# A change to a kernel

A Trainium2 kernel in raw Bass. Each change is traced through the code before it is run; then its result is given, and at the end why.

## The inputs

From the reference program:

~~~python
D_MODEL = 1024
BATCH = 1
SEQ = 256
DEPTH = 2
POOL_WINDOWS = (2, 4, 8, 16)
POOL_GROUPS = len(POOL_WINDOWS)
POOL_GROUP_DIM = D_MODEL // POOL_GROUPS
POOL_WIDTH = POOL_GROUPS * POOL_GROUP_DIM
ATTN_GROUPS = ((128, 1), (512, 4), (2048, 16))
HEADS_PER_GROUP = 4
N_HEADS = HEADS_PER_GROUP * len(ATTN_GROUPS)
HEAD_DIM = D_MODEL // 8
ATTN_WIDTH = N_HEADS * HEAD_DIM
ATTN_OUT = HEADS_PER_GROUP * HEAD_DIM
Q_BLOCK = 64
NEG_INF = -1e30
N_BUCKETS = 32
MAX_DISTANCE = 1024
D_FF = ((8 * D_MODEL // 3 + 255) // 256) * 256
CONV_WIDTH = 3
EPS = 1e-6
SPLITS = [int(s) for s in np.cumsum([POOL_WIDTH, ATTN_WIDTH, ATTN_WIDTH, ATTN_WIDTH, D_MODEL])]
IN_WIDTH = POOL_WIDTH + 3 * ATTN_WIDTH + 2 * D_MODEL
N_EVEN = (DEPTH + 1) // 2
N_ODD = DEPTH // 2
HGRN_DIM = D_MODEL // 2
HGRN_HEAD_DIM = 128
HGRN_HEADS = HGRN_DIM // HGRN_HEAD_DIM
HGRN_CHUNK = 64
S5_DIM = D_MODEL - HGRN_DIM
S5_GROUP = 16
S5_GROUPS = S5_DIM // S5_GROUP
S5_STATE = 64
S5_DT_MIN = 1e-3
def setup_inputs(seed=0):
    out = dict(first_inputs(seed))
    for name, value in second_inputs(seed + 1).items():
        if name != "x":
            out[name + "_2"] = value
    return out
def setup_inputs(seed=0):
    import zlib
    import numpy as np
    out = dict(_drawn_inputs(seed))
    spreads = {}
    factors = {'pool_scale': 2.943,
     'conv_b': 5.437,
     'norm_mix_g_2': 2.71,
     'norm_ffn_g_2': 2.87,
     'final_norm_g_2': 8.29,
     'hgrn_norm_g_2': 6.321,
     's5_a_re_2': 64.0,
     's5_a_im_2': 32.088,
     's5_log_dt_2': 31.768,
     's5_b_re_2': 43.904,
     's5_b_im_2': 45.08,
     's5_c_re_2': 44.056,
     's5_c_im_2': 44.656,
     's5_b_glu_2': 8.0,
     'mla_q_norm_g_2': 8.0,
     'mla_kv_norm_g_2': 8.0,
     'ffn_conv_b_2': 4.167}
    for name, (base, spread) in spreads.items():
        noise = np.random.default_rng([zlib.crc32(name.encode()), seed]).standard_normal(out[name].shape)
        drawn = base * np.exp(spread * noise) if base else spread * noise
        out[name] = __import__('jax').numpy.asarray(drawn.astype(out[name].dtype))
    for name, factor in factors.items():
        out[name] = (out[name] * factor).astype(out[name].dtype)
    return out
~~~

## The kernel

This version passes the check below. Parts that the changes do not touch are left out, as marked.

~~~python
from contextlib import ExitStack
import concourse.bass as bass
from concourse import mybir
import numpy as np
F32 = mybir.dt.float32
F32R = mybir.dt.float32r
I32 = mybir.dt.int32
ACT = mybir.ActivationFunctionType
ALU = mybir.AluOpType
AX = mybir.AxisListType
P = 128
S = 256
ST = S // P
D = 1024
DC = D // P
DH = 128
SLOTS = 4
# ... lines 18 to 28 left out
CLASS = 4
NC = S // CLASS
PADT = 8
# ... lines 32 to 36 left out
BANK = 512
# ... lines 38 to 44 left out
MH = 8
# ... lines 46 to 61 left out
def make_plan():
# ... lines 63 to 94 left out
    uq = [Block("uq", 0, 384, 3, ftiles(384, 3, 3), 2) for _ in range(4)]
    uk = [Block("uk", 0, 512, 2, ftiles(512, 2), 2) for _ in range(2)]
    uv = [Block("uv", 0, 512, 2, ttiles(512, 2), 2) for _ in range(2)]
# ... lines 98 to 100 left out
    out, last, bank = 0, [0] * 8, 0
    for b in plan:
        b.freed = 0
        if b.start and b.banks:
            free = (0, 2, 6) if b.halves else {1: (0, 1, 2), 2: (0, 2), 4: (0,)}[b.banks]
            bank = min(free, key=lambda k: max(last[k:k + b.banks])) if b.fixed is None else b.fixed
            b.freed = max(last[bank:bank + b.banks])
        bank = bank if b.fixed is None else b.fixed
        b.bank = bank
# ... lines 110 to 115 left out
PLAN = make_plan()
# ... lines 117 to 123 left out
def at(kind, j, n=0):
    return [i for i, b in enumerate(PLAN) if b.kind == kind and b.n == n][j]
BETWEEN = {0: ("uq", 2), 1: ("uv", 1), 2: ("uq", 3)}
# ... lines 127 to 137 left out
CCOL, NCONST = {}, 0
# ... lines 139 to 141 left out
class Side:
    def __init__(self, eng, own):
        self.eng, self.own, self.given, self.taken, self.last = eng, own, {}, {}, None
    def give(self, ins, sem=None):
        sem = sem or self.own
        ins.then_inc(sem, 1)
        self.given[sem.name] = self.given.get(sem.name, 0) + 1
        self.last = (sem, self.given[sem.name])
        return ins
    def take(self, sem, events=1):
        self.taken[sem.name] = self.taken.get(sem.name, 0) + events
        self.eng.wait_ge(sem, self.taken[sem.name])
    def settle(self):
        self.eng.wait_ge(*self.last)
def two_blocks_kernel(nc, a):
    ctx = ExitStack()
    with ctx:
        base = [(nc.sbuf_base + 31) // 32 * 32]
        def region(size):
            at = base[0]
            base[0] += size
            return at
        def tile(name, at, shape, dt=F32):
            return nc.alloc_sbuf_tensor_at(name, shape, dt, offset=at)
        K = 1024
# ... lines 167 to 176 left out
        tmp = tile("tmp", at_tmp, [P, DC, S])
# ... lines 178 to 182 left out
        rstd = tile("rstd", region(2080), [P, 2 * S + 2])
        gg = tile("gg", region(32), [P, DC])
        cos_r = tile("cos_r", region(K), [P, 1, S])
        sin_r = tile("sin_r", region(K), [P, 1, S])
# ... lines 187 to 189 left out
        bm = tile("bm", r_bm, [P, ST, SLOTS, S + 2 * NC])
        qt = tile("qt", r_hid, [P, HEADS, S])
        kt = tile("kt", r_hid + 12 * K, [P, HEADS, S])
        va = tile("va", r_hid + 24 * K, [P, ST, SLOTS * DH])
# ... lines 194 to 233 left out
        c6 = tile("c6", r_hid, [P, 6, S])
        qn = tile("qn", r_hid + 6 * K, [P, MH, S])
        rx = tile("rx", r_hid + 14 * K, [P, 4, S])
        kn = tile("kn", r_hid + 18 * K, [P, MH, S])
        v3 = tile("v3", r_hid + 26 * K, [P, ST, MH * DH])
        qr = tile("qr", r_hid + 34 * K, [P, 4, S])
# ... lines 240 to 257 left out
        tab_dram = nc.dram_tensor("bias_table", (SLOTS, P, CLASS * 2 * NC), F32, kind="Internal").ap()
        ctab_dram = nc.dram_tensor("class_table", (2 * SLOTS, P, 2 * NC), F32, kind="Internal").ap()
# ... lines 260 to 262 left out
        G = ctx.enter_context(nc.psum_tensor("gemm", [P, 4 * BANK], F32))
        A = ctx.enter_context(nc.psum_tensor("aux", [P, 4 * BANK], F32))
        ident = cst[:, CCOL["ident"]:CCOL["ident"] + P]
        rotate = cst[:, CCOL["rotate"]:CCOL["rotate"] + P]
        causal = cst[:, CCOL["causal"]:CCOL["causal"] + P]
        freq = cst[:, CCOL["freq"]:CCOL["freq"] + 1]
        ccausal = cst[:, CCOL["chunk_causal"]:CCOL["chunk_causal"] + CH].bitcast(I32)
        eps = small[:, 0:1]
        fbase, fslope, hbglu = small[:, 4:8], small[:, 8:12], small[:, 12:16]
        lbt = small[:, 16:28]
        mx, nm, sums, rs = small[:, 28:29], small[:, 29:30], small[:, 30:31], small[:, 31:32]
        m_mx, m_nm, m_sums, m_rs = ([small[:, 48 + 4 * n + 2 * k:50 + 4 * n + 2 * k] for k in range(2)] for n in range(4))
        def vec(name, c):
            return par[:, COL[name] + c:COL[name] + c + 1]
# ... lines 277 to 282 stand in the diff
        def by_class(x):
            return x.rearrange("p (m c) -> p c m", c=CLASS)
        def by_place(x):
            return x.rearrange("p (c m) -> p m c", c=CLASS)
        def in_fours(x):
            return x.rearrange("p (m c) -> p m c", c=CLASS)
        def inv_count(g):
            return cst[:, CCOL["inv_count"] + g * S:CCOL["inv_count"] + (g + 1) * S]
        def sem(name):
            return ctx.enter_context(nc.semaphore(name))
        par_in, cst_in = sem("par_in"), sem("cst_in")
# ... lines 294 to 303 left out
        read_out = sem("read_out")
# ... lines 305 to 320 left out
        conv_mid, conv_done, act_ready, act_scaled, y_hi, y_ready = (
            sem("conv_mid"), sem("conv_done"), sem("act_ready"), sem("act_scaled"), sem("y_hi"), sem("y_ready"))
        low_ready, x_scaled, gated_ready = sem("low_ready"), sem("x_scaled"), sem("gated_ready")
# ... lines 324 to 342 left out
        rot_ready, rope_ready = sem("rot_ready"), sem("rope_ready")
        final_ready = sem("final_ready")
        block = ctx.enter_context(nc.Block())
        N = len(PLAN)
        @block.sync
        def _(sp):
            def load(dst, src, s):
                sp.dma_start(dst, src).then_inc(s, 16)
# ... lines 351 to 364 left out
            def weights(i):
                b = PLAN[i]
# ... lines 367 to 384 left out
            def load_bias(c):
# ... lines 386 to 390 left out
                for k in range(CLASS):
                    at = (k - c) % CLASS * n + NC - (k < c)
                    src = bass.AP(tab_dram.tensor, at, [[CLASS * n - 1, NC], [P * CLASS * n, SLOTS], [1, NC]])
                    load(bm[rows, q, :, k * NC:(k + 1) * NC], src, bm_in)
                for k in range(2):
                    g = (k + c) % 2
                    src = bass.AP(ctab_dram.tensor, g * SLOTS * P * n + NC, [[n - 1, NC], [P * n, SLOTS], [1, NC]])
                    load(bm[rows, q, :, S + k * NC:S + (k + 1) * NC], src, bm_in)
# ... lines 399 to 426 left out
        def _(pe):
            me = Side(pe, None)
            def gemm(i, hi, lo, chunks_at=(), dst=G, middle=False):
# ... lines 430 to 436 left out
                if b.freed:
                    pe.wait_ge(read_out, b.freed)
# ... lines 439 to 445 left out
                for part in parts:
                    if i < 2 and part[0] == 2:
                        pe.wait_ge(w_lo_ready, i + 1)
                    for at, (off, kind, pairs, c0, n, t) in enumerate(b.tiles):
                        o = (b.bank * BANK if b.banks else 0) + off
                        for k in part:
# ... lines 452 to 465 left out
                            for m, (lhs, rhs) in enumerate(two):
                                mm = pe.matmul(out, lhs, rhs, start=fresh and m == 0, stop=end and m == 2,
                                               skip_group_check=True)
# ... lines 469 to 471 left out
            def gemm_halves(i, both, chunks_at=(), middle=False):
# ... lines 473 to 476 left out
                if b.freed:
                    pe.wait_ge(read_out, b.freed)
                todo = dict(chunks_at)
                dst, mm = out_banks(b), None
# ... lines 481 to 483 left out
                for part in parts:
                    for at, (off, _, pairs, c0, n, _) in enumerate(b.tiles):
                        for k in part:
# ... lines 487 to 492 left out
                            for m, (out, lhs, rhs) in enumerate((half, wide) if end else (wide, half)):
                                mm = pe.matmul(out, lhs, rhs, start=fresh and m == 0, stop=end and m == 1,
                                               skip_group_check=True)
# ... lines 496 to 498 left out
            def mean_square(chunks, outs):
                me.take(sq_ready)
                mm = None
                for cs, o in zip(chunks, outs):
                    for k, c in enumerate(cs):
                        mm = pe.matmul(A[:, o:o + S], ones[:, :], tmp[:, c, :], start=k == 0, stop=k == len(cs) - 1,
                                       skip_group_check=True)
# ... lines 506 to 524 left out
            def ffn(n, between=()):
# ... lines 526 to 532 left out
                for j in range(12):
                    wait = {0: {0: (y_ready, 4)}, 1: {8: (y_ready, 4)}, 2: {16: (y_ready, 3)}}.get(j, ())
# ... lines 535 to 537 left out
            def scores(u):
                s, q = divmod(u, ST)
                me.take(scores_read) if u else None
                mm = pe.matmul(A[:, 0:S], qt[:, s, q * P:(q + 1) * P], kt[:, s, :], start=True, stop=True,
                               skip_group_check=True)
                for k in range(2):
                    for r in range(2):
                        hd, o, n = SLOTS * (1 + (k + r) % 2) + s, S + k * NC, slice((2 * q + r) * NC, (2 * q + r + 1) * NC)
                        mm = pe.matmul(A[r * NC:(r + 1) * NC, o:o + NC], qt[:, hd, n], kt[:, hd, n], start=True, stop=True,
                                       skip_group_check=True)
# ... lines 548 to 566 left out
            def table(k):
# ... lines 568 to 570 left out
                for at, hd in enumerate(range(SLOTS, HEADS) if k else range(SLOTS)):
                    o = (CLASS + at // SLOTS) * 2 * NC if k else 0
                    mm = pe.matmul(A[:, at * n:(at + 1) * n], relw[:, hd, :], hot[:, o:o + n], start=True, stop=True,
                                   skip_group_check=True)
                me.give(mm, tab_ready)
            def mixer(layer):
                i = first("v", layer)
                for j in range(18):
# ... lines 579 to 587 left out
                    if layer == 0 and j in (3, 5):
                        if j == 3:
                            pe.wait_ge(hot_ready, 1)
                            me.take(relb_ready)
                            pe.wait_ge(read_out, PLAN[i + 1].out)
# ... lines 593 to 622 left out
            def s5_within(g):
                if g == 0:
# ... lines 625 to 627 left out
                    pe.matmul(A[:, 0:BANK], ident, s5_d.rearrange("p g d n -> p (g d n)"), start=True, stop=False,
                              skip_group_check=True)
                m = None
                for d in range(T5):
                    o = (4 * g + d) * 32
                    for part in range(2):
                        for q in range(4):
                            m = pe.matmul(A[32 * q:32 * q + 32, o:o + 32], s5_v[:, part, g, T5 - 1 - d, q, :],
                                          s5_bc[:, part, 4 * g + q, :], start=False, stop=part == 1,
                                          skip_group_check=True, tile_position=(0, 32 * q))
# ... lines 638 to 655 left out
            v24 = v2.rearrange("p (t n) -> p t n", t=ST)
            def s5_state_inputs():
                m = None
                for g in range(4):
                    for part in range(2):
                        o = (2 * g + part) * NK
                        for c in range(T5):
                            for q in range(4):
                                rows = slice(32 * q, 32 * q + 32)
                                m = pe.matmul(A[:, q * BANK + o:q * BANK + o + NK], s5_w[rows, part, g, c, :],
                                              up[rows, g, c, :], start=c == 0, stop=c == T5 - 1,
                                              skip_group_check=True, tile_position=(32 * q, 0))
                me.give(m, bu_ready)
            def s5_from_inputs():
                me.take(bu_read)
                for g in range(4):
                    for d in range(T5):
                        pe.matmul(A[:, g * S + d * NK:(g + 1) * S], s5_k[:, g, d, :, :], up[:, g, 0:T5 - d, :],
                                  start=g % 2 == 0 and d == 0, stop=False, skip_group_check=True)
            def s5_from_states(groups):
# ... lines 676 to 679 left out
                for g in groups:
                    for c in range(T5):
                        o = g * S + c * NK
                        for part in range(2):
                            for q in range(4):
                                m = pe.matmul(A[32 * q:32 * q + 32, o + 1:o + NK], s5_cw[:, part, 4 * g + q, c, :],
                                              s5_t[2 * part][:, 4 * g + q, 0:NK - 1], start=False, stop=part == 1,
                                              skip_group_check=True, tile_position=(0, 32 * q))
                if 3 in groups:
                    me.give(m, ys_ready)
            def chunk_scores():
                me.take(qd_ready)
                m = None
                for c in range(4):
                    for n in range(4):
                        r, o = CH * (n % 2), 3 * BANK + (2 * c + n // 2) * CH
                        m = pe.matmul(G[r:r + CH, o:o + CH], k4[:, c, n * CH:(n + 1) * CH],
                                      q4[:, c, n * CH:(n + 1) * CH], start=True, stop=True, skip_group_check=True)
                me.give(m, att_ready)
                for c in range(4):
                    for t in range(ST):
# ... lines 701 to 703 left out
            def chunk_state(n):
                if n == 0:
                    me.take(ket_ready)
                    pe.wait_ge(read_out, PLAN[first("ei") + 1].out)
# ... lines 708 to 710 left out
                for c in range(4):
                    m = pe.matmul(A[:, o + c * P:o + (c + 1) * P], ket[r:r + CH, 2 * c + t, :],
                                  v24[r:r + CH, t, c * P:(c + 1) * P], start=True, stop=True, skip_group_check=True)
                me.give(m, ds_ready)
            def chunk_outputs():
                me.take(st_ready, 2)
                m = None
                for c in range(4):
                    for t in range(ST):
                        o = c * S + t * P
                        m = pe.matmul(A[:, o:o + P], v24[:, t, c * P:(c + 1) * P], am[:, 2 * c + t, :],
                                      start=True, stop=False, skip_group_check=True)
                        for n in range(2 * t, 2 * t + 2):
                            if n:
                                oo = o + (n % 2) * CH
                                m = pe.matmul(A[:, oo:oo + CH], st[:, n - 1, c, :], q4[:, c, n * CH:(n + 1) * CH],
                                              start=False, stop=n % 2 == 1, skip_group_check=True)
                    if c % 2:
                        me.give(m, o_ready)
            def heads_squared():
                me.take(sq_ready)
                m = None
                for c in range(4):
                    m = pe.matmul(A[32 * c:32 * c + 32, 2 * BANK:2 * BANK + S], ones[:, 0:32], tmp[:, c, :],
                                  start=True, stop=True, skip_group_check=True, tile_position=(0, 32 * c))
                me.give(m, ms_ready)
            def spread_heads():
# ... lines 738 to 740 left out
                for c in range(4):
                    rows = slice(32 * c, 32 * c + 32)
                    m = pe.matmul(A[:, c * BANK:c * BANK + S], smask[rows, 0:P], dd[rows, 0:S],
                                  start=True, stop=True, skip_group_check=True, tile_position=(32 * c, 0))
# ... lines 745 to 751 left out
            sums_of_squares(sq2[0], 1, bank=1, ready=ms2_ready)
# ... lines 753 to 755 left out
            token_columns(G[:, 3 * BANK:3 * BANK + S])
# ... lines 757 to 776 left out
            gemm(ie + 2, xb_hi, xb_lo, {0: (x_ready, 1)}, middle=True)
            gemm(ie + 3, xb_hi, xb_lo, middle=True)
            ffn(2)
            def latent_sums(cs, o, tokens=None):
                me.take(sq_ready)
                m = None
                for c in cs:
                    m = pe.matmul(A[:, o:o + S], ones[:, :], sqm[:, c, :], start=c == cs[0], stop=c == cs[-1],
                                  skip_group_check=True)
                for t in range(ST if tokens is not None else 0):
                    for c in cs:
# ... lines 788 to 800 stand in the diff
                    norm()
                if j == 1:
                    latent_sums((0, 1), S, 2 * S)
# ... lines 804 to 817 stand in the diff
                b0 = (hd % 2) * BANK
                m = None
                for q in range(ST):
                    nk = (q + 1) * P
                    o = A[:, b0 + q * P:b0 + q * P + nk]
                    pe.matmul(o, qn[:, hd, q * P:(q + 1) * P], kn[:, hd, 0:nk], start=True, stop=False,
                              skip_group_check=True)
                    m = pe.matmul(o, qr[:, hd // 2, q * P:(q + 1) * P], kr[:, hd % 2, 0:nk], start=False,
                                  stop=True, skip_group_check=True)
                me.give(m, scores_ready)
            heads_before = me.taken.get(pv_read.name, 0)
            def head_read(hd):
                pe.wait_ge(pv_read, heads_before + hd + 1)
            def mo_chunk(c):
                head_read(c)
                for i in (first("mo"), first("mo") + 1):
                    b = PLAN[i]
                    wh = w_hi[i % SPL][:, 0:b.used].rearrange("p (c n) -> p c n", c=DC)
                    wl = w_lo[i % RAW][:, 0:b.used].rearrange("p (c n) -> p c n", c=DC)
                    if c == 0:
                        pe.wait_ge(w_lo_ready, i + 1)
                        pe.wait_ge(read_out, b.freed)
                    for t in range(2):
                        o, n = b.bank * BANK + t * S, slice(t * P, (t + 1) * P)
                        two = ((wh[:, c, n], x_hi[:, c, :]), (wh[:, c, n], x_lo[:, c, :]), (wl[:, c, n], x_hi[:, c, :]))
                        for m, (lhs, rhs) in enumerate(two):
                            mm = pe.matmul(G[:, o:o + S], lhs, rhs, start=c == 0 and t == 0 and m == 0,
                                           stop=c == DC - 1 and m == 2, skip_group_check=True)
# ... lines 846 to 848 left out
            for j in range(MH + 2):
                if j in (1, 5):
                    me.take(rope_ready)
                if j == 2:
                    turned_q(2)
                if j + 1 < MH:
                    m_scores(j + 1)
                if j == 0:
                    turned_q(1)
                if j in BETWEEN:
                    gemm(at(*BETWEEN[j]), xb_hi, xb_lo)
                for c in SHARES.get(j, ()):
                    mo_chunk(c)
                if j == 4:
                    head_read(1)
                    turned_q(3)
                if j >= 2:
# ... lines 866 to 869 left out
                    if hd == 0:
                        me.take(rope_ready)
                    if hd == 4:
                        pe.wait_ge(read_out, PLAN[at("uv", 1)].out)
                    o = 3 * BANK
                    pe.matmul(A[:, o:o + S], v3[:, 0, hd * DH:(hd + 1) * DH], pm[:, 0:S], start=True, stop=False,
                              skip_group_check=True)
                    mm = pe.matmul(A[:, o + P:o + S], v3[:, 1, hd * DH:(hd + 1) * DH], pm[:, S:S + P], start=False,
                                   stop=True, skip_group_check=True)
# ... lines 879 to 891 left out
            for c in (0, 1, 6, 7):
                if c >= 6:
                    me.take(sq_ready)
                mm = pe.matmul(A[:, 0:S], ones[:, :], tmp[:, c, :], start=c == 0, stop=c == 7, skip_group_check=True)
            me.give(mm, ms_ready)
        @block.scalar
        def _(act):
            me = Side(act, act_own)
            def split(i):
                if i >= N:
                    return
                n = PLAN[i].used
# ... lines 904 to 906 left out
                me.give(act.activation(w_hi[i % SPL][:, 0:n], raw[i % RAW][:, 0:n], ACT.Copy), w_hi_ready)
# ... lines 908 to 912 left out
            def hi(dst, src, scale=1.0):
                me.take(x_f32)
                me.give(act.activation(dst, src, ACT.Copy, scale=scale), x_hi_ready)
            def root(outs):
                me.take(ms_ready)
                for k, (dst, off, width, count_) in enumerate(outs):
                    ins = act.activation(dst, A[:, off:off + width], ACT.Sqrt, bias=eps, scale=1.0 / count_)
                me.give(ins, rms_ready)
            def feed(j, g, xh=x_hi, x=h, sq=tmp, classes=False):
                for c in (2 * j, 2 * j + 1):
                    out, src = (by_place(xh[:, c, :]), in_fours(x[:, c, :])) if classes else (xh[:, c, :], x[:, c, :])
                    ins = act.activation(out, src, ACT.Copy, scale=g(c))
# ... lines 925 to 928 left out
            def feed_after(i, g, xh=x_hi, step=1, then=lambda k: None, classes=False, fed=lambda j: None):
                for j in range(4):
# ... lines 931 to 933 left out
                    act.wait_ge(read_out, PLAN[i + step * j + step - 1].out)
# ... lines 935 to 938 left out
            def psum(i):
                act.wait_ge(mm_done, i + 1)
                return out_banks(PLAN[i])
            def ffn(n, then, xh=x_hi):
# ... lines 943 to 946 left out
                def low_half(k):
                    me.give(act.activation(low[:, k % 2, :, :], halves_of(psum(i + k))[1], ACT.Copy), low_ready)
                def y_half(j):
                    me.take(gated_ready)
                    me.give(act.activation(yh[:, 2 * j:2 * j + 2, :], cv[:, j % 2, :, :], ACT.Copy), y_hi)
# ... lines 952 to 1066 left out
            def setup_table(k):
                me.take(tab_ready)
                t = ctab.rearrange("p h n -> p (h n)") if k else tab.rearrange("p h r n -> p (h r n)")
                me.give(act.activation(t, A[:, 0:(2 if k else 4) * BANK], ACT.Copy), tab_copied)
# ... lines 1071 to 1074 left out
            def s5_turned(k):
                b = k - 1
                if 0 <= b < 8:
                    me.take(w_psum)
                    me.give(act.activation(s5_w[:, b % 2, b // 2, :, :].rearrange("p c n -> p (c n)"),
                                           A[:, BANK:2 * BANK], ACT.Copy), w_kept)
# ... lines 1081 to 1094 left out
            me.give(act.activation(rstd[:, 0:S], rstd[:, 0:S], ACT.Sqrt, bias=eps, scale=1.0 / D), rms_ready)
            for c in range(DC):
                ins = act.activation(h[:, c, :], h[:, c, :], ACT.Copy, scale=vec("norm_f", c))
            me.give(ins, h_normed)
            split_next(i + 1)
            def forget(j):
# ... lines 1101 to 1110 left out
                me.give(act.activation(key[:, j * BANK:(j + 1) * BANK], f, ACT.Copy, bias=1.0, scale=-1.0))
# ... lines 1112 to 1132 left out
            me.give(act.activation(ket.rearrange("p k n -> p (k n)"), A[:, 2 * BANK:4 * BANK], ACT.Copy), ket_ready)
            me.take(ys_ready)
            me.give(act.activation(tmp[:, 4:8, :].rearrange("p g (n c) -> p g n c", c=T5),
                                   A[:, 0:2 * BANK].rearrange("p (g c n) -> p g n c", g=4, c=T5), ACT.Gelu_apprx_tanh))
            me.settle()
            me.give(act.activation(xb_hi[:, 4:8, :], tmp[:, 4:8, :], ACT.Copy), x_hi_ready)
# ... lines 1139 to 1141 left out
            p = psum(ig)
# ... lines 1143 to 1146 left out
            hi(xb_hi[:, 4:8, :], tmp[:, 4:8, :], 0.5)
            for j in range(2):
                me.take(o_ready)
                ins = act.activation(tmp[:, 2 * j:2 * j + 2, :].rearrange("p c s -> p (c s)"),
# ... lines 1151 to 1154 left out
            for c in range(4):
                ins = act.activation(key[:, c * S:(c + 1) * S], A[:, c * S:(c + 1) * S], ACT.Copy, scale=vec("hgrn_g", c))
            me.give(ins, o_scaled)
            ie = first("eo")
            hi(xb_hi[:, 0:4, :], tmp[:, 0:4, :])
            split_next(ie)
            split_next(ie + 1)
            def feed_pair(j):
                if j % 2:
                    act.wait_ge(read_out, PLAN[ie + 2 + j // 2].out)
# ... lines 1165 to 1176 left out
            root([(rstd[:, 0:S], 0, S, D)])
            def latents(j, cs, name, c0):
                act.wait_ge(read_out, PLAN[i + j].out)
                for c in cs:
                    ins = act.activation(xb_hi[:, c, :], c6[:, c, :], ACT.Copy, scale=vec(name, c - c0))
                me.give(ins, x_hi_ready)
                k = cs[0] if cs[0] < 2 else cs[0] - 1
                return act.activation(sqm[:, k:k + len(cs), :], c6[:, cs[0]:cs[-1] + 1, :], ACT.Square)
# ... lines 1185 to 1187 left out
            root([(rstd[:, S:2 * S + 2], S, S + 2, 256)])
            me.give(latents(2, (4, 5), "q_g", 3), sq_ready)
            split_next(i + 2)
            split_next(at("uk", 0))
            root([(rstd[:, 0:S], 2 * BANK, S, 384)])
            for k in (at("uv", 0), at("uq", 0), at("uk", 1), at("uq", 1)):
                split_next(k)
            for j in range(MH + 2):
                if 1 <= j <= MH:
                    l, k = lm[:, (j - 1) % 2, :, :].rearrange("p k n -> p (k n)"), (j - 1) % 2
                    me.take(rs_ready)
                    act.activation(l[:, 0:P], l[:, 0:P], ACT.Copy, scale=m_rs[k][:, 0:1])
                    me.give(act.activation(l[:, P:3 * P], l[:, P:3 * P], ACT.Copy, scale=m_rs[k][:, 1:2]), prob_ready)
                if j < MH:
                    me.take(lg_ready)
                    l = lm[:, j % 2, :, :].rearrange("p k n -> p (k n)")
                    act.activation(l[:, 0:P], l[:, 0:P], ACT.Exp, bias=m_nm[j % 2][:, 0:1],
# ... lines 1205 to 1210 stand in the diff
                    me.take(pv_ready)
                    me.give(act.activation(x_hi[:, j - 2, :], A[:, 3 * BANK:3 * BANK + S], ACT.Copy), pv_hi)
                if 1 <= j <= MH:
                    me.take(tr_ready)
                    me.give(act.activation(pm[:, :], A[:, 2 * BANK:2 * BANK + 3 * P], ACT.Copy), pt_ready)
            i = first("mo")
            split_next(i)
            for j in range(4):
                act.wait_ge(read_out, PLAN[i + j].out)
                feed(j, named("ffn.1"), xb_hi)
                if j:
                    split_next(i + j)
            def scaled_by(j):
                for c in (2 * j, 2 * j + 1):
                    ins = act.activation(scaled[:, c, :], h[:, c, :], ACT.Copy, scale=vec("final", c))
                me.give(ins, scaled_ready)
            def squares(i):
                for j in range(3):
                    split_all(i + 3 * j, 3)
                    act.wait_ge(read_out, PLAN[i + 3 * j + 2].out)
                    me.give(act.activation(tmp[:, 2 * j:2 * j + 2, :], h[:, 2 * j:2 * j + 2, :], ACT.Square), pair_squared)
                    scaled_by(j)
                me.give(act.activation(small[:, 47:48], small[:, 0:1], ACT.Sqrt))
                for c in (6, 7):
                    me.take(last_added)
                    me.give(act.activation(tmp[:, c, :], h[:, c, :], ACT.Square), sq_ready)
            ffn(3, squares)
            root([(rstd[:, 0:S], 0, S, D)])
            scaled_by(3)
        @block.vector
        def _(v):
            me = Side(v, dve_own)
            def split(i):
                if i >= N:
                    return
                n = PLAN[i].used
# ... lines 1247 to 1252 left out
            def lo(dst, src, hi_, scale=1.0):
                me.take(x_hi_ready)
                me.give(v.scalar_tensor_tensor(out=dst, in0=src, scalar=scale, in1=hi_.bitcast(F32), op0=ALU.mult,
                                               op1=ALU.subtract), x_ready)
            def psum(i):
                v.wait_ge(mm_done, i + 1)
                return out_banks(PLAN[i])
            def feed(j, g, xh=x_hi, xl=x_lo, x=h, classes=False):
                me.take(x_hi_ready)
                for c in (2 * j, 2 * j + 1):
                    out, src, high = xl[:, c, :], x[:, c, :], xh[:, c, :].bitcast(F32)
                    if classes:
                        out, src, high = by_place(out), in_fours(src), by_place(high)
                    ins = v.scalar_tensor_tensor(out=out, in0=src, scalar=g(c), in1=high, op0=ALU.mult, op1=ALU.subtract)
# ... lines 1267 to 1269 left out
            def add_last(i):
                b, j = PLAN[i], 3
# ... lines 1272 to 1294 left out
            def root(width=S):
                me.take(rms_ready)
                me.give(v.reciprocal(rstd[:, 0:width], rstd[:, 0:width]), rstd_ready)
                me.settle()
            def by_token(dst, i, chunks=2, r=0):
                scale = rstd[:, r:r + S].rearrange("p (o s) -> p o s", o=1).to_broadcast([P, chunks, S])
                me.give(v.tensor_tensor(dst, scale, psum(i)[:, 0:chunks * S].rearrange("p (c s) -> p c s", c=chunks),
                                        ALU.mult), read_out)
            def add_h(i, j):
                hh = h[:, 2 * j:2 * j + 2, :]
                if PLAN[i].halves:
                    first_half, second_half = halves_of(psum(i))
                    me.give(v.tensor_tensor(hh, hh, first_half, ALU.add))
                    me.settle()
                    me.give(v.tensor_tensor(hh, hh, second_half, ALU.add), read_out)
                else:
                    p = psum(i)
                    if PLAN[i].kind == "wo":
# ... lines 1313 to 1316 left out
                    me.give(v.tensor_tensor(hh, hh, p, ALU.add), read_out)
            def add_halves(out, i, lows):
                first_half, _ = halves_of(psum(i))
                me.take(low_ready)
                me.give(v.tensor_tensor(out, lows, first_half, ALU.add), read_out)
            def ffn(n, g, xh=x_hi, xl=x_lo, then=lambda k: None, classes=False):
# ... lines 1323 to 1325 left out
                for j in range(PAIRS):
# ... lines 1327 to 1331 left out
                    scale = rstd[:, 0:S].rearrange("p (o s) -> p o s", o=1).to_broadcast([P, 2, S])
# ... lines 1333 to 1373 left out
            def class_values(p, g):
                for c in range(CLASS):
                    t, r = divmod(c, 2)
                    src, dst = (slice(k * NC, (k + 1) * NC) for k in (r, r if g == 1 else 1 - r))
# ... lines 1378 to 1522 left out
            def setup_angles():
# ... lines 1524 to 1535 left out
                src = theta
                for c in (C1, C2, C3):
# ... lines 1538 to 1540 left out
                    src = red
# ... lines 1542 to 1603 left out
            def queries(j):
                by_token(qb[:, j * BANK:(j + 1) * BANK].rearrange("p (c s) -> p c s", c=2), i + 4 + j)
            v24 = v2.rearrange("p (t n) -> p t n", t=ST)
            def values(j):
# ... lines 1608 to 1654 left out
            def s5_rotate_back():
                extra = tmp[:, 4:8, :].rearrange("p c s -> p (c s)")
# ... lines 1657 to 1676 left out
            queries(0)
# ... lines 1678 to 1680 left out
            queries(1)
# ... lines 1682 to 1691 left out
            me.give(v.tensor_copy(rstd[:, S:S + 2], G[:, 3 * BANK:3 * BANK + S].rearrange("p (t n) -> p t n", t=ST)[:, :, 0]))
            me.settle()
            values(0)
# ... lines 1695 to 1699 left out
            values(1)
# ... lines 1701 to 1704 left out
            att = G[:, 3 * BANK:4 * BANK].rearrange("p (k n) -> p k n", n=CH)
# ... lines 1706 to 1713 left out
            lo(xb_lo[:, 4:8, :], tmp[:, 4:8, :], xb_hi[:, 4:8, :])
# ... lines 1715 to 1720 left out
            z = tmp[:, 4:8, :].rearrange("p c s -> p (c s)")
            gated(z, z_second[:, :], z, x_f32)
            me.settle()
            me.give(v.tensor_copy(small[:, 46:47], small[:, 0:1]), read_out)
            lo(xb_lo[:, 4:8, :], tmp[:, 4:8, :], xb_hi[:, 4:8, :], 0.5)
# ... lines 1726 to 1735 left out
            me.give(v.tensor_tensor(tmp[:, 0:4, :], key.rearrange("p (c s) -> p c s", c=4),
                                    A.rearrange("p (c n) -> p c n", c=4)[:, :, 0:S], ALU.mult), x_f32)
            lo(xb_lo[:, 0:4, :], tmp[:, 0:4, :], xb_hi[:, 0:4, :])
# ... lines 1739 to 1741 left out
            def add_pair(j):
                b = PLAN[ie + 2 + j // 2]
# ... lines 1744 to 1748 left out
                me.give(v.tensor_tensor(hh, hh, out_banks(b)[:, (j % 2) * BANK:(j % 2 + 1) * BANK], ALU.add),
                        read_out if j % 2 else h_added)
# ... lines 1751 to 1760 left out
            def latents(j, cs, name, c0):
                by_token(c6[:, 2 * j:2 * j + 2, :], i + j)
# ... lines 1763 to 1765 left out
                for c in cs:
                    ins = v.scalar_tensor_tensor(out=xb_lo[:, c, :], in0=c6[:, c, :], scalar=vec(name, c - c0),
                                                 in1=xb_hi[:, c, :].bitcast(F32), op0=ALU.mult, op1=ALU.subtract)
                me.give(ins, x_ready)
            def inverse(a0, a1):
                me.take(rms_ready)
                me.give(v.reciprocal(rstd[:, a0:a1], rstd[:, a0:a1]))
                me.settle()
            def keys(j):
                p = psum(at("uk", j))
                me.give(v.tensor_tensor(kn[:, 4 * j:4 * j + 4, :],
                                        rstd[:, S:2 * S].rearrange("p (o s) -> p o s", o=1).to_broadcast([P, 4, S]),
                                        p.rearrange("p (c s) -> p c s", c=4), ALU.mult), read_out)
            def values(j):
                p = psum(at("uv", j))
                for t in range(ST):
                    ins = v.tensor_scalar(v3[:, t, j * 512:(j + 1) * 512], p[:, t * BANK:(t + 1) * BANK],
                                          rstd[:, 2 * S + t:2 * S + t + 1], None, ALU.mult)
                me.give(ins, read_out)
            def queries(j):
                p = psum(at("uq", j))
                v.tensor_tensor(qn[:, 2 * j:2 * j + 2, :],
# ... lines 1788 to 1807 stand in the diff
            inverse(S, 2 * S + 2)
            latents(2, (4, 5), "q_g", 3)
            keys(0)
            split_next(at("uk", 0))
            values(0)
            inverse(0, S)
            queries(0)
            split_next(at("uv", 0))
            rope_k()
            rope_q(0)
            split_next(at("uq", 0))
            keys(1)
            queries(1)
            split_next(at("uk", 1))
            split_next(at("uq", 1))
# ... lines 1823 to 1829 left out
                ps = A[:, k * BANK:k * BANK + 3 * P].rearrange("p (k n) -> p k n", k=3)
                v.tensor_scalar(l[:, 1, :], ps[:, 1, :], scale, None, ALU.mult)
                me.give(v.scalar_tensor_tensor(out=l[:, 0:3:2, :], in0=ps[:, 0:3:2, :], scalar=scale, in1=cz,
                                               op0=ALU.mult, op1=ALU.add), scores_read)
                me.settle()
                lf = l.rearrange("p k n -> p (k n)")
                v.tensor_reduce(m_mx[k][:, 0:1], lf[:, 0:P], AX.X, ALU.max)
                me.give(v.tensor_reduce(m_mx[k][:, 1:2], lf[:, P:3 * P], AX.X, ALU.max))
                me.settle()
                me.give(v.tensor_scalar(m_nm[k], m_mx[k], -1.0, None, ALU.mult), lg_ready)
            def m_soft_b(j):
# ... lines 1841 to 1847 stand in the diff
                if j < MH:
                    m_soft_a(j)
                if j in (0, 2, 4):
                    rope_q(1 + j // 2)
                if j - 1 in BETWEEN:
                    kind, k = BETWEEN[j - 1]
                    filled[kind](k)
                if j in (2, 3, 6):
                    split_next(at(*BETWEEN[min(j - 2, 2)]))
                if j >= 2:
                    me.take(pv_hi)
# ... lines 1859 to 1875 left out
            scale = rstd[:, 0:S].rearrange("p (o s) -> p o s", o=1).to_broadcast([P, 2, S])
            for j in range(4):
                me.take(scaled_ready)
                cs = slice(2 * j, 2 * j + 2)
                me.give(v.tensor_tensor(tmp[:, cs, :], scaled[:, cs, :], scale, ALU.mult), final_ready)
        @block.gpsimd
        def _(g):
# ... lines 1883 to 1886 left out
            def sum_squares(between=(), pairs=4):
                me.take(pair_squared)
                for j in range(1, pairs):
# ... lines 1890 to 1892 left out
                    tt(tmp[:, 0:2, :], tmp[:, 0:2, :], tmp[:, 2 * j:2 * j + 2, :], ALU.add, sums_ready if j == pairs - 1 else None)
# ... lines 1894 to 1982 left out
            def ffn(n, between=()):
                i = first("up_a", n)
                scale = rstd[:, 0:S].rearrange("p (o s) -> p o s", o=1).to_broadcast([P, 2, S])
# ... lines 1986 to 1995 left out
            for layer in range(2):
# ... lines 1997 to 2007 left out
                for j in range(4):
                    g.wait_ge(read_out, PLAN[first("u", layer) + j].out)
                    src, length = ub[:, 2 * j:2 * j + 2, :], S + 2 * PADT
                    for k in range(j + 1):
                        step = 1 << k
                        length -= step
                        dst = pool_w[k % 2]
# ... lines 2015 to 2017 left out
                        src = dst
# ... lines 2019 to 2039 left out
            g.wait_ge(read_out, PLAN[first("down", 1) + 11].out)
# ... lines 2041 to 2069 left out
def _constants():
    p = np.arange(P)
    rotate = np.zeros((P, P), np.float32)
# ... lines 2073 to 2101 left out
def _weights(a):
# ... lines 2103 to 2107 left out
    uq = a["mla_w_uq_2"][0].reshape(384, MH, 192)
# ... lines 2109 to 2198 left out
~~~

## The check

Each version is built for the chip and then run in the instruction-level simulator with its race detector on. The run must end, and the outputs must be finite and agree with the reference within bounds. A version can fail by a data race, a semaphore race, a deadlock, NaN or inf, wrong values, a read of memory that it has not written, or a refusal by the build. The simulator fills memory that was never written with NaN and refuses most reads of bytes that still belong to an earlier tile. The race detector takes semaphore waits and drains, with what follows from them, as order. Queue order serves between TensorE's matmuls and transposes, except in the row-tile case below; on another engine it does not order a compute instruction's write after an earlier compute instruction's read, whatever the distance. It also counts as data races, when nothing orders them, two engines on one PSUM bank and 32-partition quadrant, reads included; two matmuls from different row tiles of one tiling mode into one bank and quadrant; and two Pool instructions in which different Q7 cores both read or both write the same 16 partitions, the cores being counted from each operand's start partition. A wait on an engine's compute instruction covers its earlier compute instructions. Most reads of SBUF or PSUM bytes last written under another tensor's name are refused, padding included.

## Change 1, to the kernel above

~~~diff
--- before.py
+++ after.py
@@ -277,6 +277,9 @@
         def out_banks(b):
             at = (b.bank % 4) * BANK
             return (G if b.bank < 4 else A)[:, at:at + b.banks * BANK]
+        def turned_at(j=None):
+            bank, o = {0: (A, 2 * BANK), 3: (G, 3 * BANK + S)}.get(j, (A, 3 * BANK + S))
+            return bank[:, o:o + S]
         def halves_of(p):
             p = p.rearrange("p (c q s) -> p c q s", c=2, q=2)
             return p[:, :, 0, :], p[:, :, 1, :]
@@ -788,13 +791,11 @@
                         m = pe.matmul(A[:, tokens + t:tokens + t + 1], sqm[:, c, t * P:(t + 1) * P], ones[:, 0:1],
                                       start=c == cs[0], stop=c == cs[-1], skip_group_check=True)
                 me.give(m, ms_ready)
-            TURNED = 3 * BANK + S
-            def turned(src, dst=A):
-                me.give(pe.matmul(dst[:, TURNED:TURNED + S], rotate, src, start=True, stop=True, skip_group_check=True),
-                        rot_ready)
+            def turned(src, dst):
+                me.give(pe.matmul(dst, rotate, src, start=True, stop=True, skip_group_check=True), rot_ready)
             def turned_q(j):
                 pe.wait_ge(read_out, PLAN[at("uq", j)].out)
-                turned(rx[:, j, :], G if j == 3 else A)
+                turned(rx[:, j, :], turned_at(j))
             for j in range(3):
                 gemm(first("mp") + j, x_hi, x_lo, BY_PAIR if j == 0 else ())
                 if j == 0:
@@ -804,14 +805,13 @@
             gemm(at("uk", 0), xb_hi, xb_lo, {0: (x_ready, 1)})
             latent_sums((2, 3, 4), 2 * BANK)
             pe.wait_ge(read_out, PLAN[first("mp") + 1].out)
-            turned(c6[:, 2, :])
+            turned(c6[:, 2, :], turned_at())
             gemm(at("uv", 0), xb_hi, xb_lo)
             gemm(at("uq", 0), xb_hi, xb_lo, {3: (x_ready, 1), 4: (x_ready, 1)})
             gemm(at("uk", 1), xb_hi, xb_lo)
+            turned_q(0)
             gemm(at("uq", 1), xb_hi, xb_lo)
-            me.take(rope_ready)
-            turned_q(0)
-            me.take(rope_ready)
+            me.take(rope_ready, 2)
             def m_scores(hd):
                 if hd >= 2:
                     me.take(scores_read)
@@ -1205,6 +1205,13 @@
                                    accum_out=m_sums[j % 2][:, 0:1])
                     me.give(act.activation(l[:, P:3 * P], l[:, P:3 * P], ACT.Exp, bias=m_nm[j % 2][:, 1:2],
                                            accum_out=m_sums[j % 2][:, 1:2]), exp_ready)
+                if BETWEEN.get(j - 1) == ("uv", 1):
+                    p = psum(at("uv", 1))
+                    act.wait_ge(read_out, PLAN[at("uv", 1)].out - 1)
+                    for t in range(ST):
+                        ins = act.activation(v3[:, t, 512:1024], p[:, t * BANK:(t + 1) * BANK], ACT.Copy,
+                                             scale=rstd[:, 2 * S + t:2 * S + t + 1])
+                    me.give(ins, read_out)
                 if j - 1 in BETWEEN:
                     split_next(at(*BETWEEN[j - 1]))
                 if j >= 2:
@@ -1788,20 +1795,19 @@
                                 rstd[:, 0:S].rearrange("p (o s) -> p o s", o=1).to_broadcast([P, 2, S]),
                                 p[:, 0:2 * S].rearrange("p (c s) -> p c s", c=2), ALU.mult)
                 me.give(v.tensor_tensor(rx[:, j, :], rstd[:, 0:S], p[:, 2 * S:3 * S], ALU.mult), read_out)
-            TURNED = 3 * BANK + S
-            def rope(turned, src, keep, at=A):
+            def rope(turned, src, keep, at):
                 me.settle()
                 me.give(v.tensor_tensor(keep, src, cos_r[:, 0, :], ALU.mult))
                 me.take(rot_ready)
-                me.give(v.tensor_tensor(turned, sin_r[:, 0, :], at[:, TURNED:TURNED + S], ALU.mult))
+                me.give(v.tensor_tensor(turned, sin_r[:, 0, :], at, ALU.mult))
                 me.settle()
             def rope_k():
-                rope(tmp[:, 5, :], c6[:, 2, :], tmp[:, 4, :])
+                rope(tmp[:, 5, :], c6[:, 2, :], tmp[:, 4, :], turned_at())
                 me.take(kr_zero)
                 v.tensor_tensor(kr[0:64, 0, :], tmp[0:64, 5, :], tmp[0:64, 4, :], ALU.add)
                 me.give(v.tensor_tensor(kr[64:P, 1, :], tmp[64:P, 5, :], tmp[64:P, 4, :], ALU.add), rope_ready)
             def rope_q(j):
-                rope(qr[:, j, :], rx[:, j, :], tmp[:, j, :], G if j == 3 else A)
+                rope(qr[:, j, :], rx[:, j, :], tmp[:, j, :], turned_at(j))
                 me.give(v.tensor_tensor(qr[:, j, :], qr[:, j, :], tmp[:, j, :], ALU.add), rope_ready)
             latents(0, (0, 1), "kv_g", 0)
             latents(1, (3,), "q_g", 3)
@@ -1841,7 +1847,9 @@
                 k = j % 2
                 me.take(exp_ready)
                 me.give(v.reciprocal(m_rs[k], m_sums[k]), rs_ready)
-            filled = {"uq": queries, "uv": values}
+            def values_read(j):
+                v.wait_ge(read_out, PLAN[at("uv", j)].out)
+            filled = {"uq": queries, "uv": values_read}
             for j in range(MH + 2):
                 if 1 <= j <= MH:
                     m_soft_b(j - 1)
~~~

### Trace

**Step 1. The hunks in order.**
- `turned_at(j)` is new. It gives `A[:, 2*BANK:2*BANK+S]` for j=0, `G[:, 3*BANK+S:4*BANK]` for j=3, and `A[:, 3*BANK+S:4*BANK]` otherwise.
- On PE, `turned(src, dst)` takes its destination from `turned_at`.
- On PE, `turned_q(0)` moves between gemm uk1 and gemm uq1. Two separate takes of `rope_ready` become `take(rope_ready, 2)`.
- On ACT, in the head loop at j=2, two scaled copies move uv1 from PSUM to `v3[:, t, 512:1024]` and raise `read_out`.
- On DVE, `rope` reads through `turned_at`.
- On DVE, `filled["uv"]` becomes a bare wait on `read_out`.

**Step 2. Is A bank 2 free when `turned_q(0)` writes it?** The earlier user is `latent_sums((2, 3, 4), 2 * BANK)`, which ACT reads in `root([(rstd[:, 0:S], 2 * BANK, S, 384)])`. That root gives `rms_ready`. DVE `inverse(0, S)` takes it, then `queries(0)` raises `read_out`, and `turned_q(0)` starts with `pe.wait_ge(read_out, PLAN[at("uq", 0)].out)`. ACT's read therefore precedes PE's write. `rx[:, 0, :]` is written by the very instruction that gives `read_out`, so the operand is ordered too.

**Step 3. The next user of A bank 2.** ACT's `A[:, 2*BANK:2*BANK+3*P]` copy belongs to the transposes in the head loop. PE enters that loop after `me.take(rope_ready, 2)`, which covers rope_k and rope_q(0), and with them DVE's read. Between the turn and that take, PE issues gemm uq1, which shows `dst=G` by default. `m_scores(0)` uses A columns 0 to 383, in bank 0. There is no bank meeting with DVE.

**Step 4. Is the missing `rope_ready` take before `turned_q(0)` harmful?** It kept PE out of A bank 3 while DVE read the turned key. The query now lands in bank 2, and the key stays in bank 3. `turned_q(1)`, the next writer of bank 3, is issued at j=0, after the double take. `rot_ready` can stand at 2 when DVE waits for 1, but both increments come from PE matmuls, which complete in order per the Trainium skill's TensorE page. The first increment still means the key was turned. The `rope_ready` totals are unchanged: 2 before the loop, then one each at j=1, hd=0 and j=5.

**Step 5. Does the earlier wait form a cycle?** PE holds gemm uq1 until `queries(0)` has run. DVE before that does latents, keys(0), `split_next(at("uk", 0))`, values(0) and `inverse(0, S)`. In the old order rope_q(0) on DVE needed PE to be past uq1, so everything uq1 needs from DVE stood before rope_q(0). Nothing printed before `queries(0)` needs uq1 itself. The bodies of `split_next` are left out, but their DVE positions did not move. The start flag of `turned_q(0)` clears bits in bank 2 only, where the latent sum is finished.

**Step 6. Operands of the ACT copy.** `p` is two G banks read by ScalarE, which is legal. The scale is a [P, 1] SBUF column, as with `scale=m_rs[k][:, 0:1]`, and the output is fp32 SBUF. Widths are 512 on both sides. The column `rstd[:, 2*S+t]` comes from `inverse(S, 2*S+2)`, before `queries(2)` on DVE. ACT's wait for `PLAN[uv1].out - 1` covers it, provided that value is uq2's count. The order of `BETWEEN` (uq2, uv1, uq3) and one `read_out` per block support this. The lines that set `out` are left out.

**Step 7. Overwriting v3's bytes.** These bytes lay in the hidden region. ACT waits `mm_done` for uv1, which covers all earlier PE reads, and waits `read_out`, which covers earlier DVE work. The heads that use columns from 512 start at hd=4, with `pe.wait_ge(read_out, PLAN[at("uv", 1)].out)`. Heads 0 to 3 read other columns.

**Step 8. Can another increment stand in for ACT's?** DVE gives uq2 at j=1, and ACT waits for it. At j=2 DVE runs `values_read`, and only at j=3 does `queries(3)` raise `read_out`. The increments are strictly chained, so every threshold has one meaning.

**Step 9. Deadlock in the loop.** Trips are j=0 to 9.
- At j=0 PE issues scores(1), turned_q(1) and uq2.
- At j=1 PE issues scores(2) and uv1, and DVE runs queries(2).
- At j=2 ACT needs `rs_ready` and `lg_ready`, both given by DVE in its j=2 trip before `values_read`. It then needs uv1's `mm_done`, from PE j=1.
- DVE j=2 rope_q(2) needs turned_q(2), at the head of PE j=2, whose wait is uq2's `read_out`.
- ACT's `split_next(at("uq", 2))` is at j=1, ahead of the new wait.

Middle trip j=4 has rope_q(3) in G and no ACT addition. At j=9 only the tail runs. No cycle appears.

**Step 10. Do PSUM banks meet around uv1?** ACT now reads those G banks in place of DVE. Later writers wait on `b.freed`, and `turned_q(3)` into G bank 3 waits for uq3's count, which is above uv1's. DVE's reads of uq2 end before ACT starts, and those of uq3 start after `values_read`.

**Step 11. What does `Side` count?** `self.last = (sem, self.given[sem.name])` is a count per engine. If DVE gave every `read_out` before, its own count equalled the total. After this change it is one low from uv1 on. A `settle()` directly after a DVE `read_out` give would then wait for a value already reached.

In printed code after uv1, rope_q(3)'s settle follows `m_soft_a`, whose last give is `lg_ready`. In its `halves` branch `add_h` settles on its own semaphore before it gives `read_out`. `root` settles on `rstd_ready`. On ACT no printed settle follows the new give. The DVE body of `ffn` after `add_halves`, `add_last` and lines 1859 to 1875 are left out, so no failing settle can be shown. This stays an open risk.

**Step 12. Weighing.** No fault is established in the printed lines. The riskiest new access is the ACT write of v3 and its `read_out`, closed by `act.wait_ge(read_out, PLAN[at("uv", 1)].out - 1)` and `values_read`. A second risky access, the turn in A bank 2, is closed by the chain of step 2 and `take(rope_ready, 2)`. The remaining doubt is the DVE-local count in unseen parts of `ffn(3)`, which would show as a data race. The forecast is a pass.

Verdict before the run: it passes the check (chance of passing: 63 in 100).

### Result

The version failed with a data race.

~~~text
RaceCondition: Single-core race (core 0)
READ(low_93) without proper synchronization with prior op WRITE(low_93) which is DVE instruction #1027, but this READ is only synchronized with DVE instructions through #1025.
Prior Instruction I-15209 : DVE TensorTensor wait:S[low_ready]>=68 out=[dt.float32@low_93_set+512:[[1024, 128], [1, 512]]] in=[dt.float32@low_93_set+512:[[1024, 128], [1, 512]], dt.float32@gemm_set:[[2048, 128], [512, 2], [1, 256]]] op=AluOpType.add  update:S[read_out]++1
Current Instruction I-15212 : DVE TensorTensor wait:S[act_scaled]>=34 out=[dt.float32@cv_91_set:[[1024, 128], [1, 512]]] in=[dt.float32@cv_91_set:[[1024, 128], [1, 512]], dt.float32@low_93_set+512:[[1024, 128], [1, 512]]] op=AluOpType.mult  update:S[gated_ready]++1
~~~

## Trying a fix

Step 11 named this fault: `read_out` from I-15209 leaves the DVE `Side` count one low, so the `settle()` likely standing before I-15212 waits for one event too few, and DVE is ordered only through #1025, not #1027. The repair counts ACT's increment in `values_read`, where DVE waits for it, curing every later settle.

~~~diff
--- before.py
+++ after.py
@@ -1850,4 +1850,5 @@
             def values_read(j):
                 v.wait_ge(read_out, PLAN[at("uv", j)].out)
+                me.given[read_out.name] += 1
             filled = {"uq": queries, "uv": values_read}
             for j in range(MH + 2):
~~~

`values_read` runs once, for uv1, so the DVE count again equals the semaphore's total, and a settle after a later `read_out` waits for its own instruction. No semaphore, wait or give is added, and no wait exceeds what will be given. The ACT count is followed by the gives of `split_next`, so it likely never serves a settle. What remains is a fault in the rest of `ffn(3)` that this one hid; the head loop already ran clean before the stop. Chance of passing: 92 in 100.

The patched version passed the check.

The pass confirms that DVE's count of `read_out` was the fault; the patched version was not run on a chip. The count was low because ACT gave uv1's increment, not through the give of I-15209, which DVE does count. The patch cures it: a later settle waits for its own instruction again, with no excess order, and nothing of the change is given up. That a `settle()` stands between the two instructions remains a guess at left-out lines, as the try's "likely" says. The added line could stand anywhere between DVE's `read_out` gives for uq2 and uq3.

## Why change 1 failed

A `settle()` after a give on a shared semaphore orders that give only if the engine's local count equals the semaphore's value. This follows from the printed `Side`. Before the change every printed `read_out` give was DVE's, which kept the two equal.

That DVE needs the wait at all comes from the message and the Trainium skill's VectorE page: the DRAIN does not make a same-engine read-after-write safe. Whether a chip gives wrong data here is unclear and not run. The page measured stale tails on consecutive operations, and one intervening DVE operation removes them; this pair walks the same 512 columns in order.

The trace in hindsight. Step 11 had the mechanism: "it is one low from uv1 on". It then closed on "no failing settle can be shown", and step 12 reduced a broken invariant to a remaining doubt.

The printed code made a failure likely. `add_halves` ends in a give on `read_out`, so right after it `self.last` holds the low count. The message shows that its output is then multiplied on DVE, and a DVE `settle()` between the two would wait for one event too few. The whole of `ffn(3)` runs after uv1, so such uses are exposed all through it, not in one rare place.

Step 8's "every threshold has one meaning" holds for waits taken from `PLAN[...].out` but passes over the thresholds that `settle()` forms from `given`. The bank, `rope_ready` and deadlock steps (2 to 5, 9, 10) agree with the printed lines, and the patched version keeps those changes.

To carry over. When an increment of a shared semaphore moves to another engine or is added on one, check every helper that forms wait values from a per-engine count of its own gives. A count left one low makes each later settle on that semaphore pass one event early.
